# A change to a kernel

A Trainium2 kernel in Tile. Each change is traced through the code before it is run; then its result is given, and at the end why.

## The inputs

From the reference program:

~~~python
D_MODEL = 2048
BATCH = 1
SEQ = 512
DEPTH = 1
N_MIXERS = 2
GRID_W = 64
N_HEADS = 16
HEAD_DIM = D_MODEL // N_HEADS
WIN_H_MAX = 8
WIN_W = 16
CONV_WIDTH = 31
D_FF = 4 * D_MODEL
N_CONV_LAYERS = (DEPTH + N_MIXERS - 1) // N_MIXERS
N_NA_LAYERS = DEPTH // N_MIXERS
NORM_EPS = 1e-5
kernel_name = "hybrid_conformer_natten_encoder"
_drawn_inputs = setup_inputs
def setup_inputs(seed: int = 0) -> dict:
    key = jax.random.key(seed)
    ks = jax.random.split(key, 24)
    def nrm(k, shape, scale):
        return jax.random.normal(k, shape, jnp.float32) * scale
    d = D_MODEL
    return {
        "x": nrm(ks[0], (BATCH, SEQ, d), 1.0),
        "norm_mix_g": 1.0 + nrm(ks[1], (DEPTH, d), 0.02),
        "norm_ffn_g": 1.0 + nrm(ks[2], (DEPTH, d), 0.02),
        "final_norm_g": 1.0 + nrm(ks[3], (d,), 0.02),
        "conv_w_pw1": nrm(ks[4], (N_CONV_LAYERS, d, 2 * d), d ** -0.5),
        "conv_b_pw1": nrm(ks[5], (N_CONV_LAYERS, 2 * d), 0.02),
        "conv_w_dw": nrm(ks[6], (N_CONV_LAYERS, CONV_WIDTH, d), CONV_WIDTH ** -0.5),
        "conv_b_dw": nrm(ks[7], (N_CONV_LAYERS, d), 0.02),
        "conv_ln_g": 1.0 + nrm(ks[8], (N_CONV_LAYERS, d), 0.02),
        "conv_ln_b": nrm(ks[9], (N_CONV_LAYERS, d), 0.02),
        "conv_w_pw2": nrm(ks[10], (N_CONV_LAYERS, d, d), d ** -0.5),
        "conv_b_pw2": nrm(ks[11], (N_CONV_LAYERS, d), 0.02),
        "na_w_qkv": nrm(ks[12], (N_NA_LAYERS, d, 3 * d), d ** -0.5),
        "na_b_qkv": nrm(ks[13], (N_NA_LAYERS, 3 * d), 0.02),
        "na_rpb": nrm(ks[14], (N_NA_LAYERS, N_HEADS, 2 * WIN_H_MAX - 1, 2 * WIN_W - 1), 0.1),
        "na_w_o": nrm(ks[15], (N_NA_LAYERS, d, d), d ** -0.5),
        "na_b_o": nrm(ks[16], (N_NA_LAYERS, d), 0.02),
        "ffn_w_up": nrm(ks[17], (DEPTH, d, D_FF), d ** -0.5),
        "ffn_w_down": nrm(ks[18], (DEPTH, D_FF, d), D_FF ** -0.5),
    }
def setup_inputs(seed=0):
    import zlib
    import numpy as np
    out = dict(_drawn_inputs(seed))
    spreads = {}
    factors = {'norm_mix_g': 4.394,
     'norm_ffn_g': 3.32,
     'final_norm_g': 8.683,
     'conv_b_pw1': 4.394,
     'conv_ln_g': 4.199,
     'conv_ln_b': 4.88,
     'conv_b_pw2': 3.203,
     'conv_b_dw': 7.13}
    for name, (base, spread) in spreads.items():
        noise = np.random.default_rng([zlib.crc32(name.encode()), seed]).standard_normal(out[name].shape)
        drawn = base * np.exp(spread * noise) if base else spread * noise
        out[name] = __import__('jax').numpy.asarray(drawn.astype(out[name].dtype))
    for name, factor in factors.items():
        out[name] = (out[name] * factor).astype(out[name].dtype)
    return out
~~~

## The kernel

This version passes the check below.

~~~python
from contextlib import ExitStack
import concourse.bass as bass
import concourse.tile as tile
from concourse import mybir
from concourse.masks import make_identity
from concourse._compat import with_exitstack
F32 = mybir.dt.float32
F32R = mybir.dt.float32r
AF = mybir.ActivationFunctionType
ALU = mybir.AluOpType
PSUM = bass.MemoryType.PSUM
P = 128
T = 512
D = 2048
DFF = 8192
NK = D // P
CW = 31
HALF = CW // 2
UW = T + CW - 1
EPS = 1e-5
C_GMIX, C_GFFN, C_GFIN, C_BA, C_BG, C_BDW, C_LNG, C_LNB, C_BPW2 = (16 * i for i in range(9))
HT = T // 2
EDGE = HT + 16
POOL_TAPS = [5] * 14 + [10]
LAST_POOL, LAST_PE = (4, 4), (4, 14)
PE_TAPS = max(LAST_PE)
PRE = 2
PRO_PIECES = 2
SHIFT_FROM = 4
WARM = 16
FF_CHUNK = 1024
FIN_POOL = (3, 7)
@with_exitstack
def conformer_layer(ctx: ExitStack, tc: tile.TileContext, xT, vecs, wdw, w1, w2, wup, wdn, outT):
    nc = tc.nc
    const = ctx.enter_context(tc.tile_pool(name="const", bufs=1))
    acts = ctx.enter_context(tc.tile_pool(name="acts", bufs=1))
    wpool = ctx.enter_context(tc.tile_pool(name="wpool", bufs=4))
    pp = ctx.enter_context(tc.tile_pool(name="pp", bufs=4, space=PSUM))
    vec = const.tile([P, 144], F32, name="vec")
    wd = const.tile([P, NK, CW], F32, name="wd")
    ones = const.tile([P, P], F32, name="ones")
    nc.vector.memset(ones, 1.0)
    ident = const.tile([P, P], F32, name="ident")
    make_identity(nc, ident)
    tiny = const.tile([P, 1], F32, name="tiny")
    nc.scalar.activation(out=tiny, in_=ones[:, 0:1], func=AF.Sigmoid)
    nmean = const.tile([P, P], F32, name="nmean")
    nc.vector.memset(nmean, -1.0 / P)
    mhalf = const.tile([P, 4], F32, name="mhalf")
    nc.vector.memset(mhalf, -0.5)
    def col(base, k):
        return vec[:, base + k : base + k + 1]
    pieces = []
    w1v = w1.rearrange("(k p) (s c) -> p s k c", p=P, s=2)
    for j in range(NK):
        for k in range(0, NK, 4):
            pieces.append((w1v[:, :, k : k + 4, j * P : (j + 1) * P], [P, 2, 4, P]))
    n_p1 = len(pieces)
    def wide(w, r0, c0):
        pieces.append((w[r0 : r0 + 2 * P, c0 : c0 + 512].rearrange("(k p) c -> p k c", p=P), [P, 2, 512]))
    for g in range(4):
        for k in range(0, NK, 2):
            wide(w2, k * P, g * 512)
    for c in range(DFF // FF_CHUNK):
        for g in range(FF_CHUNK // 512):
            for k in range(0, NK, 2):
                wide(wup, k * P, c * FF_CHUNK + g * 512)
        for g in range(4):
            for k in range(0, FF_CHUNK // P, 2):
                wide(wdn, c * FF_CHUNK + k * P, g * 512)
    raws, prepped = {}, {}
    state = {"raw": 0, "prep": 0}
    def fetch(upto):
        while state["raw"] < min(upto, len(pieces)):
            i = state["raw"]
            src, shape = pieces[i]
            r = wpool.tile(shape, F32, tag="wr", name=f"wr{i}")
            if len(shape) == 4:
                for s in range(2):
                    nc.sync.dma_start(out=r[:, s], in_=src[:, s])
            else:
                nc.sync.dma_start(out=r, in_=src)
            raws[i] = r
            state["raw"] += 1
    def prep(upto):
        fetch(upto + 2)
        while state["prep"] < min(upto, len(pieces)):
            i = state["prep"]
            shape = pieces[i][1]
            r = raws.pop(i)
            hi = wpool.tile(shape, F32R, tag="wh", name=f"wh{i}")
            lo = wpool.tile(shape, F32R, tag="wl", name=f"wl{i}")
            eng = nc.gpsimd if PRO_PIECES <= i < n_p1 + 2 else nc.vector
            for sl in (slice(0, 1), slice(1, 2)) if i == 0 else (slice(0, 2),):
                nc.scalar.copy(out=hi[:, sl], in_=r[:, sl])
                eng.tensor_tensor(out=lo[:, sl], in0=r[:, sl], in1=hi[:, sl].bitcast(F32), op=ALU.subtract)
            prepped[i] = (hi, lo)
            state["prep"] += 1
    def mm3(out, wh, wl, xh, xl, start, stop, **kw):
        nc.tensor.matmul(out, lhsT=wh, rhs=xh, start=start, stop=False, **kw)
        nc.tensor.matmul(out, lhsT=wh, rhs=xl, start=False, stop=False, **kw)
        nc.tensor.matmul(out, lhsT=wl, rhs=xh, start=False, stop=stop, **kw)
    def bank(tag, name):
        return pp.tile([P, T], F32, tag=tag, name=name)
    def spread(r, name, pool, out=None):
        n = r.shape[1]
        dg = pool.tile([P, n, P], F32, tag=f"diag{n}", name=f"dg_{name}", bufs=1)
        nc.vector.tensor_tensor(
            out=dg,
            in0=ident[:, None, :].to_broadcast([P, n, P]),
            in1=r[:, :, None].to_broadcast([P, n, P]),
            op=ALU.mult,
        )
        if out is None:
            out = bank("x", f"sp_{name}")[:, 0 : n * P]
        nc.tensor.matmul(out, lhsT=ones, rhs=dg.rearrange("p a b -> p (a b)"), start=True, stop=True)
        return out
    def colsum(b, c0, parts, t0, n, first, last):
        for i, part in enumerate(parts):
            for t in range(n):
                nc.tensor.matmul(
                    b[:, c0 + t : c0 + t + 1],
                    lhsT=part[:, t0 + t * P : t0 + (t + 1) * P],
                    rhs=ones[:, 0:1],
                    start=first and i == 0 and t == 0,
                    stop=last and i == len(parts) - 1,
                    skip_group_check=True,
                )
    def rms_scale(parts, name, pool, t0=0, n=4):
        b = bank("x", f"cs_{name}")
        colsum(b, 0, parts, t0, n, True, True)
        ms = pool.tile([P, n], F32, tag=f"ms{n}", name=f"ms_{name}", bufs=2)
        nc.vector.tensor_scalar(out=ms, in0=b[:, 0:n], scalar1=1.0 / D, scalar2=EPS, op0=ALU.mult, op1=ALU.add)
        r = pool.tile([P, n], F32, tag=f"rr{n}", name=f"rr_{name}", bufs=2)
        nc.gpsimd.tensor_tensor(out=r, in0=ms, in1=mhalf[:, 0:n], op=ALU.pow)
        return spread(r, name, pool)
    p1 = ExitStack()
    ph1 = p1.enter_context(tc.tile_pool(name="ph1", bufs=2, reuse_waits="tile"))
    warm = bank("x", "warm")
    for _ in range(WARM):
        nc.tensor.matmul(warm[:, 0:P], lhsT=ones, rhs=ones, start=True, stop=True)
    xg = [ph1.tile([P, 4, T], F32, tag=f"v{g}", name=f"x{g}", bufs=1) for g in range(4)]
    def load_x(k, n):
        nc.sync.dma_start(
            out=xg[k // 4][:, k % 4 : k % 4 + n, :],
            in_=xT[k * P : (k + n) * P].rearrange("(k p) t -> p k t", p=P),
        )
    nc.scalar.dma_start(out=vec, in_=vecs)
    load_x(0, 1)
    fetch(1)
    load_x(1, 1)
    load_x(2, 2)
    load_x(4, 2)
    fetch(2)
    load_x(6, 2)
    load_x(8, 4)
    fetch(3)
    load_x(12, 4)
    fetch(4)
    nc.sync.dma_start(out=wd, in_=wdw)
    ubuf = [ph1.tile([P, UW], F32, tag=f"u{i}", name=f"u{i}", bufs=1) for i in range(3)]
    for u in ubuf:
        nc.gpsimd.memset(u[:, 0:HALF], 0.0)
        nc.gpsimd.memset(u[:, HALF + T : UW], 0.0)
    def x_of(k):
        return xg[k // 4][:, k % 4, :]
    def split_scaled(pool, tag, name, src, g):
        hi = pool.tile([P, T], F32R, tag=tag[0], name=f"{name}h", bufs=1)
        lo = pool.tile([P, T], F32R, tag=tag[1], name=f"{name}l", bufs=1)
        nc.scalar.activation(out=hi, in_=src, func=AF.Copy, scale=g)
        nc.vector.scalar_tensor_tensor(
            out=lo, in0=src, scalar=g, in1=hi.bitcast(F32), op0=ALU.mult, op1=ALU.subtract
        )
        return hi, lo
    ah, al = [None] * NK, [None] * NK
    ssp = bank("x", "ssx")
    ss = ph1.tile([P, T], F32, tag="S", name="ss", bufs=1)
    for k in range(NK):
        if k % 4 == 0:
            prep(k // 4 + 1)
        ah[k], al[k] = split_scaled(acts, (f"a{2 * k}", f"a{2 * k + 1}"), f"hx{k}", x_of(k), col(C_GMIX, k))
    for k in range(NK):
        sq = ph1.tile([P, T], F32, tag="sq", name=f"sqx{k}")
        if k % 2:
            nc.gpsimd.tensor_mul(out=sq, in0=x_of(k), in1=x_of(k))
        else:
            nc.scalar.activation(out=sq, in_=x_of(k), func=AF.Square)
        if k == 0:
            nc.vector.tensor_copy(out=ssp, in_=sq)
        else:
            nc.vector.tensor_add(out=ss if k == NK - 1 else ssp, in0=sq, in1=ssp)
    def pw1(j, t0=0, n=T, more=False):
        pa, pg = bank("mm", f"pa{j}_{t0}")[:, 0:n], bank("mm", f"pg{j}_{t0}")[:, 0:n]
        for k in range(0, NK, 4):
            i = 4 * j + k // 4
            prep(min(i + 4, n_p1))
            wh, wl = prepped[i] if more else prepped.pop(i)
            for kk in range(4):
                xh, xl = ah[k + kk][:, t0 : t0 + n], al[k + kk][:, t0 : t0 + n]
                for s, b in ((0, pa), (1, pg)):
                    mm3(b, wh[:, s, kk], wl[:, s, kk], xh, xl, k + kk == 0, k + kk == NK - 1)
        return pa, pg
    vg = [None] * 4
    box = {}
    def glu(j, pa, pg, t0=0):
        n = pa.shape[1]
        tg = ph1.tile([P, T], F32, tag="tg", name=f"tg{j}_{t0}", bufs=1)[:, 0:n]
        if j < PRE:
            nc.vector.tensor_mul(out=tg, in0=pg, in1=box["rmix"])
            pg = tg
        nc.scalar.activation(out=tg, in_=pg, func=AF.Sigmoid, bias=col(C_BG, j))
        if j == NK - 1 and t0:
            nc.scalar.activation(out=tiny, in_=tg[:, 0:1], func=AF.Silu)
        if j < PRE:
            ta = ph1.tile([P, T], F32, tag="ta", name=f"ta{j}", bufs=1)
            nc.vector.tensor_mul(out=ta, in0=pa, in1=box["rmix"])
            pa = ta
        nc.vector.scalar_tensor_tensor(
            out=ubuf[j % 3][:, HALF + t0 : HALF + t0 + n],
            in0=pa,
            scalar=col(C_BA, j),
            in1=tg,
            op0=ALU.add,
            op1=ALU.mult,
        )
    def conv(j, npool, npe=0, t0=0, n=T):
        u = ubuf[j % 3][:, t0 : t0 + n + CW - 1]
        pc = box["nkt"][:, t0 : t0 + n] if j >= SHIFT_FROM else None
        for c in range(npool):
            pm = ph1.tile([P, T], F32, tag="pm", name=f"pm{j}_{t0}_{c}", bufs=3)[:, 0:n]
            if c == 0:
                nc.scalar.activation(
                    out=pm, in_=u[:, 0:n], func=AF.Identity, scale=wd[:, j, 0:1], bias=col(C_BDW, j)
                )
            else:
                nc.scalar.activation(out=pm, in_=u[:, c : c + n], func=AF.Copy, scale=wd[:, j, c : c + 1])
            if pc is None:
                pc = pm
            else:
                pn = ph1.tile([P, T], F32, tag="pc", name=f"pc{j}_{t0}_{c}")[:, 0:n]
                nc.gpsimd.tensor_add(out=pn, in0=pc, in1=pm)
                pc = pn
        if npe:
            acce = bank("mm", f"acce{t0}")[:, 0:n]
            for i in range(npe):
                c = CW - 1 - i
                nc.tensor.matmul(acce, lhsT=box["dgw"][:, i], rhs=u[:, c : c + n], start=i == 0, stop=i == npe - 1)
        vt = ph1.tile([P, T], F32, tag="vt", name=f"vt{j}_{t0}")[:, 0:n]
        chain = [bank("x", f"acc{j}_{t0}{i}")[:, 0:n] for i in range(2)]
        end = CW - npe
        for c in range(npool, end):
            acc = chain[(c - npool) % 2]
            if c < npool + 2:
                nc.vector.tensor_scalar_mul(out=acc, in0=u[:, c : c + n], scalar1=wd[:, j, c : c + 1])
            else:
                nc.vector.scalar_tensor_tensor(
                    out=acc if c < end - 1 else vt,
                    in0=u[:, c : c + n],
                    scalar=wd[:, j, c : c + 1],
                    in1=acc,
                    op0=ALU.mult,
                    op1=ALU.add,
                )
        nc.vector.tensor_add(out=vt, in0=vt, in1=chain[(end - npool) % 2])
        if j % 4 == 0:
            vg[j // 4] = ph1.tile([P, 4, T], F32, tag=f"v{j // 4}", name=f"v{j // 4}", bufs=1)
        v = vg[j // 4][:, j % 4, t0 : t0 + n]
        if j == NK - 1:
            if npe:
                nc.vector.tensor_add(out=vt, in0=vt, in1=acce)
            nc.vector.tensor_add(out=v, in0=vt, in1=pc)
        else:
            nc.gpsimd.tensor_add(out=v, in0=vt, in1=pc)
    def shift():
        kb = bank("x", "kb")
        nc.tensor.matmul(kb, lhsT=nmean, rhs=vg[0][:, 0, :], start=True, stop=True)
        box["nkt"] = ph1.tile([P, T], F32, name="nkt", bufs=1)
        nc.scalar.copy(out=box["nkt"], in_=kb)
    def sums(j):
        v = vg[j // 4][:, j % 4, :]
        if j < SHIFT_FROM:
            nc.gpsimd.tensor_add(out=v, in0=v, in1=box["nkt"])
        sq = ph1.tile([P, T], F32, tag="sq", name=f"sq{j}")
        nc.scalar.activation(out=sq, in_=v, func=AF.Square)
        if j == 0:
            box["S"] = ph1.tile([P, T], F32, tag="S", name="S", bufs=1)
            box["Q"] = ph1.tile([P, T], F32, tag="Q", name="Q", bufs=1)
            nc.gpsimd.tensor_copy(out=box["S"], in_=v)
            nc.gpsimd.tensor_copy(out=box["Q"], in_=sq)
        else:
            nc.gpsimd.tensor_add(out=box["S"], in0=box["S"], in1=v)
            nc.gpsimd.tensor_add(out=box["Q"], in0=box["Q"], in1=sq)
    for j in range(NK - 1):
        banks = pw1(j)
        if j == 0:
            rbank = rms_scale([ss], "mix", ph1)
            box["rmix"] = ph1.tile([P, T], F32, name="rmix", bufs=1)
            nc.scalar.copy(out=box["rmix"], in_=rbank)
        if j == PRE - 1:
            for k in range(NK):
                t = ph1.tile([P, T], F32, tag="pm", name=f"xn{k}", bufs=3)
                nc.vector.tensor_mul(out=t, in0=x_of(k), in1=rbank)
                ah[k], al[k] = split_scaled(acts, (f"a{2 * k}", f"a{2 * k + 1}"), f"hn{k}", t, col(C_GMIX, k))
        glu(j, *banks)
        if j == 3:
            shift()
            for i in range(2):
                sums(i)
        if j >= 1:
            conv(j - 1, POOL_TAPS[j - 1])
            if j >= 3:
                sums(j - 1)
        if j == NK - 3:
            box["dgw"] = ph1.tile([P, PE_TAPS, P], F32, name="dgw", bufs=1)
            for i in range(PE_TAPS):
                c = CW - 1 - i
                nc.scalar.activation(out=box["dgw"][:, i], in_=ident, func=AF.Copy, scale=wd[:, NK - 1, c : c + 1])
    last = NK - 1
    halves = (0, HT)
    banks_a = pw1(last, 0, EDGE, more=True)
    conv(last - 1, POOL_TAPS[last - 1])
    sums(last - 1)
    banks_b = pw1(last, HT, HT)
    glu(last, *banks_a)
    conv(last, LAST_POOL[0], LAST_PE[0], 0, HT)
    glu(last, *(b[:, EDGE - HT : HT] for b in banks_b), EDGE)
    S, Q = box["S"], box["Q"]
    def ln_stats(h):
        t0 = halves[h]
        vlast = vg[last // 4][:, last % 4, :]
        sq = ph1.tile([P, T], F32, tag="sq", name=f"sql{h}")
        nc.scalar.activation(out=sq[:, t0 : t0 + HT], in_=vlast[:, t0 : t0 + HT], func=AF.Square)
        cb = bank("x", f"lnsum{h}")
        colsum(cb, 0, [S], t0, 2, True, False)
        colsum(cb, 2, [Q], t0, 2, False, False)
        colsum(cb, 0, [vlast], t0, 2, False, True)
        colsum(cb, 2, [sq], t0, 2, False, True)
        nmu = ph1.tile([P, 2], F32, name=f"nmu{h}", bufs=1)
        nc.vector.tensor_scalar_mul(out=nmu, in0=cb[:, 0:2], scalar1=-1.0 / D)
        m2 = ph1.tile([P, 2], F32, name=f"m2{h}", bufs=1)
        nc.vector.tensor_mul(out=m2, in0=nmu, in1=nmu)
        var = ph1.tile([P, 2], F32, name=f"var{h}", bufs=1)
        nc.vector.scalar_tensor_tensor(
            out=var, in0=cb[:, 2:4], scalar=1.0 / D, in1=m2, op0=ALU.mult, op1=ALU.subtract
        )
        nc.vector.tensor_scalar(out=var, in0=var, scalar1=0.0, scalar2=EPS, op0=ALU.max, op1=ALU.add)
        lnr = ph1.tile([P, 2], F32, name=f"lnr{h}", bufs=1)
        nc.gpsimd.tensor_tensor(out=lnr, in0=var, in1=mhalf[:, 0:2], op=ALU.pow)
        sb = bank("x", f"lnsp{h}")
        spread(nmu, f"mu{h}", ph1, sb[:, 0:HT])
        nc.scalar.copy(out=mus[:, t0 : t0 + HT], in_=sb[:, 0:HT])
        spread(lnr, f"lnr{h}", ph1, sb[:, HT:T])
        return sb[:, HT:T]
    sh, sl = [None] * NK, [None] * NK
    mus = ph1.tile([P, T], F32, tag="rmix2", name="mus", bufs=1)
    def ln(k, h, on_vector):
        tok = slice(halves[h], halves[h] + HT)
        v = vg[k // 4][:, k % 4, tok]
        t = ph1.tile([P, T], F32, tag="pc", name=f"lt{k}_{h}")[:, 0:HT]
        (nc.vector if on_vector else nc.gpsimd).tensor_add(out=t, in0=v, in1=mus[:, tok])
        t2 = ph1.tile([P, T], F32, tag="vt", name=f"lu{k}_{h}")[:, 0:HT]
        nc.vector.tensor_mul(out=t2, in0=t, in1=rstd[h])
        s = ph1.tile([P, T], F32, tag="pm", name=f"ls{k}_{h}", bufs=3)[:, 0:HT]
        nc.scalar.activation(out=s, in_=t2, func=AF.Silu, scale=col(C_LNG, k), bias=col(C_LNB, k))
        if h == 0:
            sh[k] = acts.tile([P, T], F32R, tag=f"a{2 * k}", name=f"sh{k}")
            sl[k] = acts.tile([P, T], F32R, tag=f"a{2 * k + 1}", name=f"sl{k}")
        nc.scalar.copy(out=sh[k][:, tok], in_=s)
        nc.vector.tensor_sub(out=sl[k][:, tok], in0=s, in1=sh[k][:, tok].bitcast(F32))
    rstd = [ln_stats(0)]
    conv(last, LAST_POOL[1], LAST_PE[1], HT, HT)
    prep(n_p1 + 4)
    for k in range(3):
        ln(k, 0, k < 2)
    rstd.append(ln_stats(1))
    for k in range(3, 8):
        ln(k, 0, False)
    for k in range(8):
        ln(k, 1, k < 2)
    for k in range(8, NK):
        for h in range(2):
            ln(k, h, False)
    p1.close()
    ph2 = ctx.enter_context(tc.tile_pool(name="ph2", bufs=2, reuse_waits="tile"))
    ng = {"n": 0}
    pi = {"i": n_p1}
    def group(nk, rows_hi, rows_lo, midway=None, split=0):
        tag = "mm" if ng["n"] % 2 == 0 else "x"
        n = ng["n"]
        ng["n"] += 1
        banks = [bank(tag, f"g{n}_{m}") for m in range(4)]
        i0 = pi["i"]
        pi["i"] += nk // 2
        spans = [(h * HT, HT, p) for h in range(2) for p in range(split)]
        spans += [(0, T, p) for p in range(split, nk // 2)]
        for t0, w, p in spans:
            prep(i0 + p + 3)
            if midway is not None and p == nk // 4:
                midway()
            wh, wl = prepped[i0 + p]
            tok = slice(t0, t0 + w)
            order = [(kk, m) for kk in range(2) for m in range(4)]
            if w < T:
                order = [(kk, m) for m in range(4) for kk in range(2)]
            for kk, m in order:
                k = 2 * p + kk
                c = slice(m * P, (m + 1) * P)
                mm3(
                    banks[m][:, tok],
                    wh[:, kk, c],
                    wl[:, kk, c],
                    rows_hi[k][:, tok],
                    rows_lo[k][:, tok],
                    k == 0 and t0 == 0,
                    k == nk - 1,
                    skip_group_check=split > 0,
                )
        return banks
    hT = [ph2.tile([P, 4, T], F32, tag=f"h{g}", name=f"h{g}", bufs=1) for g in range(4)]
    for g in range(4):
        nc.sync.dma_start(out=hT[g], in_=xT[g * 4 * P : (g + 1) * 4 * P].rearrange("(k p) t -> p k t", p=P))
    gh, gl = [], []
    Q2 = ph2.tile([P, T], F32, tag="Q2", name="Q2", bufs=1)
    for g in range(4):
        banks = group(NK, sh, sl, split=4 if g == 0 else 0)
        for m in range(4):
            k = 4 * g + m
            h = hT[g][:, m, :]
            nc.vector.scalar_tensor_tensor(
                out=h, in0=banks[m], scalar=col(C_BPW2, k), in1=h, op0=ALU.add, op1=ALU.add
            )
            if g < 3:
                hi, lo = split_scaled(ph2, (f"b{2 * k}", f"b{2 * k + 1}"), f"g{k}", h, col(C_GFFN, k))
            else:
                hi, lo = split_scaled(acts, (f"a{16 + 2 * m}", f"a{17 + 2 * m}"), f"g{k}", h, col(C_GFFN, k))
            gh.append(hi)
            gl.append(lo)
            sq = ph2.tile([P, T], F32, tag="sq", name=f"sqh{k}")
            nc.scalar.activation(out=sq, in_=h, func=AF.Square)
            if k == 0:
                nc.gpsimd.tensor_copy(out=Q2, in_=sq)
            else:
                nc.gpsimd.tensor_add(out=Q2, in0=Q2, in1=sq)
    r2 = const.tile([P, T], F32, name="r2")
    def ffn_scale():
        nc.scalar.copy(out=r2, in_=rms_scale([Q2], "ffn", ph2))
    n_chunks = DFF // FF_CHUNK
    kc = FF_CHUNK // P
    Q3 = ph2.tile([P, T], F32, tag="Q2", name="Q3", bufs=1)
    for c in range(n_chunks):
        zh, zl = [], []
        for g in range(kc // 4):
            banks = group(NK, gh, gl, ffn_scale if c == 0 and g == 0 else None)
            for m in range(4):
                k = 4 * g + m
                t = acts.tile([P, T], F32, tag=f"a{24 + k % 3}", name=f"zt{c}_{k}")
                nc.vector.scalar_tensor_tensor(
                    out=t, in0=banks[m], scalar=0.0, in1=r2, op0=ALU.max, op1=ALU.mult
                )
                z = acts.tile([P, T], F32, tag=f"a{27 + k % 3}", name=f"z{c}_{k}")
                nc.scalar.activation(out=z, in_=t, func=AF.Square)
                hi = acts.tile([P, T], F32R, tag=f"a{2 * k}", name=f"zh{c}_{k}")
                lo = acts.tile([P, T], F32R, tag=f"a{2 * k + 1}", name=f"zl{c}_{k}")
                nc.scalar.copy(out=hi, in_=z)
                nc.vector.tensor_sub(out=lo, in0=z, in1=hi.bitcast(F32))
                zh.append(hi)
                zl.append(lo)
        for g in range(4):
            end = c == n_chunks - 1
            tail = end and g == 3
            banks = group(kc, zh, zl, split=kc // 2 if tail else 0)
            for t0, w in ((0, HT), (HT, HT)) if tail else ((0, T),):
                tok = slice(t0, t0 + w)
                parts = [Q3]
                for m in range(4):
                    k = 4 * g + m
                    h = hT[g][:, m, tok]
                    nc.vector.tensor_add(out=h, in0=h, in1=banks[m][:, tok])
                    if end:
                        sq = ph2.tile([P, T], F32, tag=f"b{k}", name=f"sqo{k}_{t0}", bufs=1)
                        nc.scalar.activation(out=sq[:, tok], in_=h, func=AF.Square)
                        nc.scalar.activation(out=h, in_=h, func=AF.Copy, scale=col(C_GFIN, k))
                        if t0:
                            parts.append(sq)
                        elif k == 0:
                            nc.vector.tensor_copy(out=Q3[:, tok], in_=sq[:, tok])
                        else:
                            nc.vector.tensor_add(out=Q3[:, tok], in0=Q3[:, tok], in1=sq[:, tok])
                if not tail:
                    continue
                rf = rms_scale(parts, f"fin{t0}", ph2, t0, 2)
                rfs = ph2.tile([P, T], F32, tag="sq", name=f"rfs{t0}")[:, 0:HT]
                nc.scalar.copy(out=rfs, in_=rf)
                for gg in range(4):
                    for k2 in range(0, 4, 2):
                        h2 = hT[gg][:, k2 : k2 + 2, tok]
                        if 2 * gg + k2 // 2 in FIN_POOL:
                            nc.gpsimd.tensor_mul(out=h2, in0=h2, in1=rfs[:, None, :].to_broadcast([P, 2, HT]))
                        else:
                            nc.vector.tensor_mul(out=h2, in0=h2, in1=rf[:, None, :].to_broadcast([P, 2, HT]))
                    nc.sync.dma_start(
                        out=outT[4 * gg * P : 4 * (gg + 1) * P, tok].rearrange("(k p) t -> p k t", p=P),
                        in_=hT[gg][:, :, tok],
                    )
def kernel(**inputs):
    import numpy as np
    import concourse.bacc as bacc
    from concourse.bass_utils import run_bass_kernel_spmd
    a = {k: np.asarray(v) for k, v in inputs.items()}
    def cols(v):
        return v.reshape(-1, P).T
    arrays = {
        "xT": np.ascontiguousarray(a["x"][0].T),
        "vecs": np.ascontiguousarray(
            np.concatenate(
                [
                    cols(a["norm_mix_g"][0]),
                    cols(a["norm_ffn_g"][0]),
                    cols(a["final_norm_g"]),
                    cols(a["conv_b_pw1"][0]),
                    cols(a["conv_b_dw"][0]),
                    cols(a["conv_ln_g"][0]),
                    cols(a["conv_ln_b"][0]),
                    cols(a["conv_b_pw2"][0]),
                ],
                axis=1,
            )
        ),
        "wdw": np.ascontiguousarray(a["conv_w_dw"][0].reshape(CW, NK, P).transpose(2, 1, 0)),
        "w1": np.ascontiguousarray(a["conv_w_pw1"][0]),
        "w2": np.ascontiguousarray(a["conv_w_pw2"][0]),
        "wup": np.ascontiguousarray(a["ffn_w_up"][0]),
        "wdn": np.ascontiguousarray(a["ffn_w_down"][0]),
    }
    nc = bacc.Bacc("TRN2", target_bir_lowering=False, num_devices=1)
    args = [
        nc.dram_tensor(n, v.shape, mybir.dt.from_np(v.dtype), kind="ExternalInput").ap() for n, v in arrays.items()
    ]
    out = nc.dram_tensor("outT", (D, T), F32, kind="ExternalOutput").ap()
    with tile.TileContext(nc, schedule_with_timeline_sim=True) as tc:
        conformer_layer(tc, *args, out)
    r = run_bass_kernel_spmd(nc, [arrays], core_ids=[0])
    return np.ascontiguousarray(r.results[0]["outT"].T)[None]
~~~

## The check

Each version is built for the chip and then run in the instruction-level simulator with its race detector on. The run must end, and the outputs must be finite and agree with the reference within bounds. A version can fail by a data race, a semaphore race, a deadlock, NaN or inf, wrong values, a read of memory that it has not written, or a refusal by the build. The simulator fills memory that was never written with NaN and refuses most reads of bytes that still belong to an earlier tile. Tile gives a tile its slot at its first write; tiles of one tag take their slots in the order in which the code first writes them, while other ready work may be reordered; a deadlock over slots is found when the kernel is built. The race detector takes semaphore waits and drains, with what follows from them, as order. Queue order serves between TensorE's matmuls and transposes, except in the row-tile case below; on another engine it does not order a compute instruction's write after an earlier compute instruction's read, whatever the distance. It also counts as data races, when nothing orders them, two engines on one PSUM bank and 32-partition quadrant, reads included; two matmuls from different row tiles of one tiling mode into one bank and quadrant; and two Pool instructions in which different Q7 cores both read or both write the same 16 partitions, the cores being counted from each operand's start partition. A wait on an engine's compute instruction covers its earlier compute instructions. Most reads of SBUF or PSUM bytes last written under another tensor's name are refused, padding included.

## Change 1, to the kernel above

~~~diff
--- before.py
+++ after.py
@@ -25,9 +25,14 @@
 LAST_POOL, LAST_PE = (4, 4), (4, 14)
 PE_TAPS = max(LAST_PE)
 PRE = 2
-PRO_PIECES = 2
+SQ_ENG = "APAAAPAAAPAAAPAA"
+PRO_PIECES = 4
 SHIFT_FROM = 4
-WARM = 16
+WARM = 12
+X_AT = (1, 3, 6)
+PE_AT = (4, 9, 11)
+LN_FIRST = 3
+LN_AT = ((0, 2), (0, 3), (HT, 0))
 FF_CHUNK = 1024
 FIN_POOL = (3, 7)
 @with_exitstack
@@ -36,7 +41,8 @@
     const = ctx.enter_context(tc.tile_pool(name="const", bufs=1))
     acts = ctx.enter_context(tc.tile_pool(name="acts", bufs=1))
     wpool = ctx.enter_context(tc.tile_pool(name="wpool", bufs=4))
-    pp = ctx.enter_context(tc.tile_pool(name="pp", bufs=4, space=PSUM))
+    pp = ctx.enter_context(tc.tile_pool(name="pp", bufs=1, space=PSUM))
+    ctx.enter_context(tc.manual_schedule(engines={mybir.EngineType.PE}))
     vec = const.tile([P, 144], F32, name="vec")
     wd = const.tile([P, NK, CW], F32, name="wd")
     ones = const.tile([P, P], F32, name="ones")
@@ -101,9 +107,10 @@
         nc.tensor.matmul(out, lhsT=wh, rhs=xh, start=start, stop=False, **kw)
         nc.tensor.matmul(out, lhsT=wh, rhs=xl, start=False, stop=False, **kw)
         nc.tensor.matmul(out, lhsT=wl, rhs=xh, start=False, stop=stop, **kw)
+    banks_of = {"mm": 4, "x": 3, "y": 1}
     def bank(tag, name):
-        return pp.tile([P, T], F32, tag=tag, name=name)
-    def spread(r, name, pool, out=None):
+        return pp.tile([P, T], F32, tag=tag, name=name, bufs=banks_of[tag])
+    def spread(r, name, pool, out=None, tag="x"):
         n = r.shape[1]
         dg = pool.tile([P, n, P], F32, tag=f"diag{n}", name=f"dg_{name}", bufs=1)
         nc.vector.tensor_tensor(
@@ -113,7 +120,7 @@
             op=ALU.mult,
         )
         if out is None:
-            out = bank("x", f"sp_{name}")[:, 0 : n * P]
+            out = bank(tag, f"sp_{name}")[:, 0 : n * P]
         nc.tensor.matmul(out, lhsT=ones, rhs=dg.rearrange("p a b -> p (a b)"), start=True, stop=True)
         return out
     def colsum(b, c0, parts, t0, n, first, last):
@@ -127,17 +134,17 @@
                     stop=last and i == len(parts) - 1,
                     skip_group_check=True,
                 )
-    def rms_scale(parts, name, pool, t0=0, n=4):
-        b = bank("x", f"cs_{name}")
+    def rms_sum(parts, name, pool, t0=0, n=4, tag="x"):
+        b = bank(tag, f"cs_{name}")
         colsum(b, 0, parts, t0, n, True, True)
         ms = pool.tile([P, n], F32, tag=f"ms{n}", name=f"ms_{name}", bufs=2)
         nc.vector.tensor_scalar(out=ms, in0=b[:, 0:n], scalar1=1.0 / D, scalar2=EPS, op0=ALU.mult, op1=ALU.add)
         r = pool.tile([P, n], F32, tag=f"rr{n}", name=f"rr_{name}", bufs=2)
         nc.gpsimd.tensor_tensor(out=r, in0=ms, in1=mhalf[:, 0:n], op=ALU.pow)
-        return spread(r, name, pool)
+        return r
     p1 = ExitStack()
     ph1 = p1.enter_context(tc.tile_pool(name="ph1", bufs=2, reuse_waits="tile"))
-    warm = bank("x", "warm")
+    warm = bank("y", "warm")
     for _ in range(WARM):
         nc.tensor.matmul(warm[:, 0:P], lhsT=ones, rhs=ones, start=True, stop=True)
     xg = [ph1.tile([P, 4, T], F32, tag=f"v{g}", name=f"x{g}", bufs=1) for g in range(4)]
@@ -180,23 +187,25 @@
         if k % 4 == 0:
             prep(k // 4 + 1)
         ah[k], al[k] = split_scaled(acts, (f"a{2 * k}", f"a{2 * k + 1}"), f"hx{k}", x_of(k), col(C_GMIX, k))
-    for k in range(NK):
-        sq = ph1.tile([P, T], F32, tag="sq", name=f"sqx{k}")
-        if k % 2:
-            nc.gpsimd.tensor_mul(out=sq, in0=x_of(k), in1=x_of(k))
+        sq = ph1.tile([P, T], F32, tag=("sq", "vt", "pc")[k % 3], name=f"sqx{k}")
+        eng = SQ_ENG[k]
+        if eng == "A":
+            nc.scalar.activation(out=sq, in_=x_of(k), func=AF.Square)
         else:
-            nc.scalar.activation(out=sq, in_=x_of(k), func=AF.Square)
+            (nc.gpsimd if eng == "P" else nc.vector).tensor_mul(out=sq, in0=x_of(k), in1=x_of(k))
         if k == 0:
             nc.vector.tensor_copy(out=ssp, in_=sq)
         else:
             nc.vector.tensor_add(out=ss if k == NK - 1 else ssp, in0=sq, in1=ssp)
-    def pw1(j, t0=0, n=T, more=False):
+    def pw1(j, t0=0, n=T, more=False, hooks=None):
         pa, pg = bank("mm", f"pa{j}_{t0}")[:, 0:n], bank("mm", f"pg{j}_{t0}")[:, 0:n]
         for k in range(0, NK, 4):
             i = 4 * j + k // 4
             prep(min(i + 4, n_p1))
             wh, wl = prepped[i] if more else prepped.pop(i)
             for kk in range(4):
+                if hooks and k + kk in hooks:
+                    hooks[k + kk]()
                 xh, xl = ah[k + kk][:, t0 : t0 + n], al[k + kk][:, t0 : t0 + n]
                 for s, b in ((0, pa), (1, pg)):
                     mm3(b, wh[:, s, kk], wl[:, s, kk], xh, xl, k + kk == 0, k + kk == NK - 1)
@@ -224,9 +233,9 @@
             op0=ALU.add,
             op1=ALU.mult,
         )
-    def conv(j, npool, npe=0, t0=0, n=T):
+    def conv(j, npool, t0=0, n=T, npe=0):
         u = ubuf[j % 3][:, t0 : t0 + n + CW - 1]
-        pc = box["nkt"][:, t0 : t0 + n] if j >= SHIFT_FROM else None
+        pc = None
         for c in range(npool):
             pm = ph1.tile([P, T], F32, tag="pm", name=f"pm{j}_{t0}_{c}", bufs=3)[:, 0:n]
             if c == 0:
@@ -241,46 +250,59 @@
                 pn = ph1.tile([P, T], F32, tag="pc", name=f"pc{j}_{t0}_{c}")[:, 0:n]
                 nc.gpsimd.tensor_add(out=pn, in0=pc, in1=pm)
                 pc = pn
-        if npe:
-            acce = bank("mm", f"acce{t0}")[:, 0:n]
-            for i in range(npe):
-                c = CW - 1 - i
-                nc.tensor.matmul(acce, lhsT=box["dgw"][:, i], rhs=u[:, c : c + n], start=i == 0, stop=i == npe - 1)
         vt = ph1.tile([P, T], F32, tag="vt", name=f"vt{j}_{t0}")[:, 0:n]
-        chain = [bank("x", f"acc{j}_{t0}{i}")[:, 0:n] for i in range(2)]
+        if n < T:
+            b = bank("x", f"acc{j}_{t0}")
+            chain = [b[:, 0:n], b[:, n : 2 * n]]
+        else:
+            chain = [bank("x", f"acc{j}_{i}") for i in range(2)]
         end = CW - npe
         for c in range(npool, end):
             acc = chain[(c - npool) % 2]
-            if c < npool + 2:
+            src = acc
+            if c == npool and j >= SHIFT_FROM:
+                src = box["kb"][:, t0 : t0 + n]
+            elif c < npool + 2:
                 nc.vector.tensor_scalar_mul(out=acc, in0=u[:, c : c + n], scalar1=wd[:, j, c : c + 1])
-            else:
-                nc.vector.scalar_tensor_tensor(
-                    out=acc if c < end - 1 else vt,
-                    in0=u[:, c : c + n],
-                    scalar=wd[:, j, c : c + 1],
-                    in1=acc,
-                    op0=ALU.mult,
-                    op1=ALU.add,
-                )
+                continue
+            nc.vector.scalar_tensor_tensor(
+                out=acc if c < end - 1 else vt,
+                in0=u[:, c : c + n],
+                scalar=wd[:, j, c : c + 1],
+                in1=src,
+                op0=ALU.mult,
+                op1=ALU.add,
+            )
         nc.vector.tensor_add(out=vt, in0=vt, in1=chain[(end - npool) % 2])
-        if j % 4 == 0:
+        if j % 4 == 0 and t0 == 0:
             vg[j // 4] = ph1.tile([P, 4, T], F32, tag=f"v{j // 4}", name=f"v{j // 4}", bufs=1)
         v = vg[j // 4][:, j % 4, t0 : t0 + n]
-        if j == NK - 1:
-            if npe:
-                nc.vector.tensor_add(out=vt, in0=vt, in1=acce)
-            nc.vector.tensor_add(out=v, in0=vt, in1=pc)
-        else:
+        if j < NK - 1:
             nc.gpsimd.tensor_add(out=v, in0=vt, in1=pc)
+            return
+        nc.vector.tensor_add(out=vt, in0=vt, in1=pc)
+        def merge():
+            nc.vector.tensor_add(out=v, in0=vt, in1=acce[:, t0 : t0 + n])
+        return merge
+    def conv_pe(acce, t0, n, i0, i1, npe):
+        u = ubuf[(NK - 1) % 3]
+        for i in range(i0, i1):
+            c = CW - 1 - i
+            nc.tensor.matmul(
+                acce[:, t0 : t0 + n],
+                lhsT=box["dgw"][:, i],
+                rhs=u[:, t0 + c : t0 + c + n],
+                start=i == 0,
+                stop=i == npe - 1,
+                skip_group_check=True,
+            )
     def shift():
-        kb = bank("x", "kb")
-        nc.tensor.matmul(kb, lhsT=nmean, rhs=vg[0][:, 0, :], start=True, stop=True)
-        box["nkt"] = ph1.tile([P, T], F32, name="nkt", bufs=1)
-        nc.scalar.copy(out=box["nkt"], in_=kb)
+        box["kb"] = bank("y", "kb")
+        nc.tensor.matmul(box["kb"], lhsT=nmean, rhs=vg[0][:, 0, :], start=True, stop=True)
     def sums(j):
         v = vg[j // 4][:, j % 4, :]
         if j < SHIFT_FROM:
-            nc.gpsimd.tensor_add(out=v, in0=v, in1=box["nkt"])
+            nc.vector.tensor_add(out=v, in0=v, in1=box["kb"])
         sq = ph1.tile([P, T], F32, tag="sq", name=f"sq{j}")
         nc.scalar.activation(out=sq, in_=v, func=AF.Square)
         if j == 0:
@@ -291,17 +313,26 @@
         else:
             nc.gpsimd.tensor_add(out=box["S"], in0=box["S"], in1=v)
             nc.gpsimd.tensor_add(out=box["Q"], in0=box["Q"], in1=sq)
+    def x_sum():
+        with tc.high_priority():
+            box["rr"] = rms_sum([ss], "mix", ph1)
+    def x_scale():
+        with tc.high_priority():
+            box["rbank"] = spread(box["rr"], "mix", ph1)
+            box["rmix"] = ph1.tile([P, T], F32, name="rmix", bufs=1)
+            nc.scalar.copy(out=box["rmix"], in_=box["rbank"])
     for j in range(NK - 1):
-        banks = pw1(j)
-        if j == 0:
-            rbank = rms_scale([ss], "mix", ph1)
-            box["rmix"] = ph1.tile([P, T], F32, name="rmix", bufs=1)
-            nc.scalar.copy(out=box["rmix"], in_=rbank)
+        banks = pw1(j, hooks={X_AT[1]: x_sum, X_AT[2]: x_scale} if j == X_AT[0] else None)
+        if j < PRE - 1:
+            held = banks
+            continue
         if j == PRE - 1:
             for k in range(NK):
                 t = ph1.tile([P, T], F32, tag="pm", name=f"xn{k}", bufs=3)
-                nc.vector.tensor_mul(out=t, in0=x_of(k), in1=rbank)
+                nc.vector.tensor_mul(out=t, in0=x_of(k), in1=box["rbank"])
                 ah[k], al[k] = split_scaled(acts, (f"a{2 * k}", f"a{2 * k + 1}"), f"hn{k}", t, col(C_GMIX, k))
+            if PRE == 2:
+                glu(0, *held)
         glu(j, *banks)
         if j == 3:
             shift()
@@ -322,45 +353,49 @@
     conv(last - 1, POOL_TAPS[last - 1])
     sums(last - 1)
     banks_b = pw1(last, HT, HT)
+    S, Q = box["S"], box["Q"]
+    acce = bank("x", "acce")
     glu(last, *banks_a)
-    conv(last, LAST_POOL[0], LAST_PE[0], 0, HT)
+    merge = conv(last, LAST_POOL[0], 0, HT, LAST_PE[0])
+    conv_pe(acce, 0, HT, 0, LAST_PE[0], LAST_PE[0])
+    merge()
     glu(last, *(b[:, EDGE - HT : HT] for b in banks_b), EDGE)
-    S, Q = box["S"], box["Q"]
+    def ln_sums(h):
+        colsum(cols, 4 * h, [S], halves[h], 2, h == 0, False)
+        colsum(cols, 4 * h + 2, [Q], halves[h], 2, False, False)
     def ln_stats(h):
         t0 = halves[h]
         vlast = vg[last // 4][:, last % 4, :]
         sq = ph1.tile([P, T], F32, tag="sq", name=f"sql{h}")
         nc.scalar.activation(out=sq[:, t0 : t0 + HT], in_=vlast[:, t0 : t0 + HT], func=AF.Square)
-        cb = bank("x", f"lnsum{h}")
-        colsum(cb, 0, [S], t0, 2, True, False)
-        colsum(cb, 2, [Q], t0, 2, False, False)
-        colsum(cb, 0, [vlast], t0, 2, False, True)
-        colsum(cb, 2, [sq], t0, 2, False, True)
+        colsum(cols, 4 * h, [vlast], t0, 2, False, True)
+        colsum(cols, 4 * h + 2, [sq], t0, 2, False, True)
+        c = cols[:, 4 * h : 4 * h + 4]
+        m2 = ph1.tile([P, 2], F32, name=f"m2{h}", bufs=1)
         nmu = ph1.tile([P, 2], F32, name=f"nmu{h}", bufs=1)
-        nc.vector.tensor_scalar_mul(out=nmu, in0=cb[:, 0:2], scalar1=-1.0 / D)
-        m2 = ph1.tile([P, 2], F32, name=f"m2{h}", bufs=1)
+        nc.vector.tensor_scalar_mul(out=nmu, in0=c[:, 0:2], scalar1=-1.0 / D)
         nc.vector.tensor_mul(out=m2, in0=nmu, in1=nmu)
         var = ph1.tile([P, 2], F32, name=f"var{h}", bufs=1)
         nc.vector.scalar_tensor_tensor(
-            out=var, in0=cb[:, 2:4], scalar=1.0 / D, in1=m2, op0=ALU.mult, op1=ALU.subtract
+            out=var, in0=c[:, 2:4], scalar=1.0 / D, in1=m2, op0=ALU.mult, op1=ALU.subtract
         )
         nc.vector.tensor_scalar(out=var, in0=var, scalar1=0.0, scalar2=EPS, op0=ALU.max, op1=ALU.add)
         lnr = ph1.tile([P, 2], F32, name=f"lnr{h}", bufs=1)
         nc.gpsimd.tensor_tensor(out=lnr, in0=var, in1=mhalf[:, 0:2], op=ALU.pow)
-        sb = bank("x", f"lnsp{h}")
-        spread(nmu, f"mu{h}", ph1, sb[:, 0:HT])
-        nc.scalar.copy(out=mus[:, t0 : t0 + HT], in_=sb[:, 0:HT])
-        spread(lnr, f"lnr{h}", ph1, sb[:, HT:T])
-        return sb[:, HT:T]
+        return nmu, lnr
+    def ln_mean(h, nmu):
+        b = rstd[:, HT:T] if h == 0 else cols[:, HT:T]
+        spread(nmu, f"mu{h}", ph1, b)
+        nc.scalar.copy(out=mus[:, halves[h] : halves[h] + HT], in_=b)
     sh, sl = [None] * NK, [None] * NK
-    mus = ph1.tile([P, T], F32, tag="rmix2", name="mus", bufs=1)
+    mus = ph1.tile([P, T], F32, name="mus", bufs=1)
     def ln(k, h, on_vector):
         tok = slice(halves[h], halves[h] + HT)
         v = vg[k // 4][:, k % 4, tok]
         t = ph1.tile([P, T], F32, tag="pc", name=f"lt{k}_{h}")[:, 0:HT]
         (nc.vector if on_vector else nc.gpsimd).tensor_add(out=t, in0=v, in1=mus[:, tok])
         t2 = ph1.tile([P, T], F32, tag="vt", name=f"lu{k}_{h}")[:, 0:HT]
-        nc.vector.tensor_mul(out=t2, in0=t, in1=rstd[h])
+        nc.vector.tensor_mul(out=t2, in0=t, in1=rstd[:, tok])
         s = ph1.tile([P, T], F32, tag="pm", name=f"ls{k}_{h}", bufs=3)[:, 0:HT]
         nc.scalar.activation(out=s, in_=t2, func=AF.Silu, scale=col(C_LNG, k), bias=col(C_LNB, k))
         if h == 0:
@@ -368,36 +403,54 @@
             sl[k] = acts.tile([P, T], F32R, tag=f"a{2 * k + 1}", name=f"sl{k}")
         nc.scalar.copy(out=sh[k][:, tok], in_=s)
         nc.vector.tensor_sub(out=sl[k][:, tok], in0=s, in1=sh[k][:, tok].bitcast(F32))
-    rstd = [ln_stats(0)]
-    conv(last, LAST_POOL[1], LAST_PE[1], HT, HT)
+    npe = LAST_PE[1]
+    merge = conv(last, LAST_POOL[1], HT, HT, npe)
+    rstd = bank("x", "rstd")
+    cols = bank("y", "cols")
+    conv_pe(acce, HT, HT, 0, PE_AT[0], npe)
+    ln_sums(0)
+    ln_sums(1)
+    conv_pe(acce, HT, HT, PE_AT[0], PE_AT[1], npe)
+    with tc.high_priority():
+        nmu, lnr = ln_stats(0)
+    conv_pe(acce, HT, HT, PE_AT[1], PE_AT[2], npe)
+    with tc.high_priority():
+        ln_mean(0, nmu)
+    conv_pe(acce, HT, HT, PE_AT[2], npe, npe)
+    with tc.high_priority():
+        spread(lnr, "lnr0", ph1, rstd[:, 0:HT])
+        for k in range(LN_FIRST):
+            ln(k, 0, k < 2)
+    merge()
     prep(n_p1 + 4)
-    for k in range(3):
-        ln(k, 0, k < 2)
-    rstd.append(ln_stats(1))
-    for k in range(3, 8):
+    for k in range(LN_FIRST, 8):
         ln(k, 0, False)
-    for k in range(8):
-        ln(k, 1, k < 2)
-    for k in range(8, NK):
-        for h in range(2):
-            ln(k, h, False)
-    p1.close()
-    ph2 = ctx.enter_context(tc.tile_pool(name="ph2", bufs=2, reuse_waits="tile"))
+    def second_sums():
+        box["b"] = ln_stats(1)
+    def second_mean():
+        ln_mean(1, box["b"][0])
+    def second_scale():
+        spread(box["b"][1], "lnr1", ph1, rstd[:, HT:T])
+        for k in range(8):
+            ln(k, 1, k < 2)
+        for k in range(8, NK):
+            for h in range(2):
+                ln(k, h, False)
+        p1.close()
     ng = {"n": 0}
     pi = {"i": n_p1}
-    def group(nk, rows_hi, rows_lo, midway=None, split=0):
-        tag = "mm" if ng["n"] % 2 == 0 else "x"
+    def group(nk, rows_hi, rows_lo, hooks=None, split=0):
         n = ng["n"]
         ng["n"] += 1
-        banks = [bank(tag, f"g{n}_{m}") for m in range(4)]
+        banks = box["banks"] = [bank("mm" if n % 2 == 0 else "xxxy"[m], f"g{n}_{m}") for m in range(4)]
         i0 = pi["i"]
         pi["i"] += nk // 2
         spans = [(h * HT, HT, p) for h in range(2) for p in range(split)]
         spans += [(0, T, p) for p in range(split, nk // 2)]
         for t0, w, p in spans:
             prep(i0 + p + 3)
-            if midway is not None and p == nk // 4:
-                midway()
+            if hooks and (t0, p) in hooks:
+                hooks[t0, p]()
             wh, wl = prepped[i0 + p]
             tok = slice(t0, t0 + w)
             order = [(kk, m) for kk in range(2) for m in range(4)]
@@ -417,13 +470,21 @@
                     skip_group_check=split > 0,
                 )
         return banks
-    hT = [ph2.tile([P, 4, T], F32, tag=f"h{g}", name=f"h{g}", bufs=1) for g in range(4)]
+    hT = []
+    gh, gl = [], []
+    Q2 = None
     for g in range(4):
-        nc.sync.dma_start(out=hT[g], in_=xT[g * 4 * P : (g + 1) * 4 * P].rearrange("(k p) t -> p k t", p=P))
-    gh, gl = [], []
-    Q2 = ph2.tile([P, T], F32, tag="Q2", name="Q2", bufs=1)
-    for g in range(4):
-        banks = group(NK, sh, sl, split=4 if g == 0 else 0)
+        hooks = {}
+        if g == 0:
+            hooks = {LN_AT[0]: second_sums, LN_AT[1]: second_mean, LN_AT[2]: second_scale}
+        banks = group(NK, sh, sl, hooks, split=4 if g == 0 else 0)
+        if g == 0:
+            ph2 = ctx.enter_context(tc.tile_pool(name="ph2", bufs=2, reuse_waits="tile"))
+            for i in range(4):
+                t = ph2.tile([P, 4, T], F32, tag=f"h{i}", name=f"h{i}", bufs=1)
+                nc.sync.dma_start(out=t, in_=xT[i * 4 * P : (i + 1) * 4 * P].rearrange("(k p) t -> p k t", p=P))
+                hT.append(t)
+            Q2 = ph2.tile([P, T], F32, tag="Q2", name="Q2", bufs=1)
         for m in range(4):
             k = 4 * g + m
             h = hT[g][:, m, :]
@@ -443,15 +504,18 @@
             else:
                 nc.gpsimd.tensor_add(out=Q2, in0=Q2, in1=sq)
     r2 = const.tile([P, T], F32, name="r2")
+    def ffn_sum():
+        box["rr"] = rms_sum([Q2], "ffn", ph2)
     def ffn_scale():
-        nc.scalar.copy(out=r2, in_=rms_scale([Q2], "ffn", ph2))
+        nc.scalar.copy(out=r2, in_=spread(box["rr"], "ffn", ph2))
+    ffn_hooks = {(0, 3): ffn_sum, (0, 5): ffn_scale}
     n_chunks = DFF // FF_CHUNK
     kc = FF_CHUNK // P
     Q3 = ph2.tile([P, T], F32, tag="Q2", name="Q3", bufs=1)
     for c in range(n_chunks):
         zh, zl = [], []
         for g in range(kc // 4):
-            banks = group(NK, gh, gl, ffn_scale if c == 0 and g == 0 else None)
+            banks = group(NK, gh, gl, ffn_hooks if c == 0 and g == 0 else None)
             for m in range(4):
                 k = 4 * g + m
                 t = acts.tile([P, T], F32, tag=f"a{24 + k % 3}", name=f"zt{c}_{k}")
@@ -468,41 +532,59 @@
                 zl.append(lo)
         for g in range(4):
             end = c == n_chunks - 1
-            tail = end and g == 3
-            banks = group(kc, zh, zl, split=kc // 2 if tail else 0)
-            for t0, w in ((0, HT), (HT, HT)) if tail else ((0, T),):
-                tok = slice(t0, t0 + w)
-                parts = [Q3]
-                for m in range(4):
-                    k = 4 * g + m
-                    h = hT[g][:, m, tok]
-                    nc.vector.tensor_add(out=h, in0=h, in1=banks[m][:, tok])
-                    if end:
-                        sq = ph2.tile([P, T], F32, tag=f"b{k}", name=f"sqo{k}_{t0}", bufs=1)
-                        nc.scalar.activation(out=sq[:, tok], in_=h, func=AF.Square)
-                        nc.scalar.activation(out=h, in_=h, func=AF.Copy, scale=col(C_GFIN, k))
-                        if t0:
-                            parts.append(sq)
-                        elif k == 0:
-                            nc.vector.tensor_copy(out=Q3[:, tok], in_=sq[:, tok])
-                        else:
-                            nc.vector.tensor_add(out=Q3[:, tok], in0=Q3[:, tok], in1=sq[:, tok])
-                if not tail:
-                    continue
-                rf = rms_scale(parts, f"fin{t0}", ph2, t0, 2)
-                rfs = ph2.tile([P, T], F32, tag="sq", name=f"rfs{t0}")[:, 0:HT]
-                nc.scalar.copy(out=rfs, in_=rf)
-                for gg in range(4):
-                    for k2 in range(0, 4, 2):
-                        h2 = hT[gg][:, k2 : k2 + 2, tok]
-                        if 2 * gg + k2 // 2 in FIN_POOL:
-                            nc.gpsimd.tensor_mul(out=h2, in0=h2, in1=rfs[:, None, :].to_broadcast([P, 2, HT]))
-                        else:
-                            nc.vector.tensor_mul(out=h2, in0=h2, in1=rf[:, None, :].to_broadcast([P, 2, HT]))
-                    nc.sync.dma_start(
-                        out=outT[4 * gg * P : 4 * (gg + 1) * P, tok].rearrange("(k p) t -> p k t", p=P),
-                        in_=hT[gg][:, :, tok],
-                    )
+            if end and g == 3:
+                break
+            banks = group(kc, zh, zl)
+            for m in range(4):
+                k = 4 * g + m
+                h = hT[g][:, m, :]
+                nc.vector.tensor_add(out=h, in0=h, in1=banks[m])
+                if end:
+                    sq = ph2.tile([P, T], F32, tag=f"b{k}", name=f"sqo{k}", bufs=1)
+                    nc.scalar.activation(out=sq, in_=h, func=AF.Square)
+                    nc.scalar.activation(out=h, in_=h, func=AF.Copy, scale=col(C_GFIN, k))
+                    if k == 0:
+                        nc.vector.tensor_copy(out=Q3, in_=sq)
+                    else:
+                        nc.vector.tensor_add(out=Q3, in0=Q3, in1=sq)
+    sqs = [ph2.tile([P, T], F32, tag=f"b{12 + m}", name=f"sqo{12 + m}", bufs=1) for m in range(4)]
+    def finish(t0):
+        tok = slice(t0, t0 + HT)
+        for m in range(4):
+            h = hT[3][:, m, tok]
+            nc.vector.tensor_add(out=h, in0=h, in1=box["banks"][m][:, tok])
+            nc.scalar.activation(out=sqs[m][:, tok], in_=h, func=AF.Square)
+            nc.scalar.activation(out=h, in_=h, func=AF.Copy, scale=col(C_GFIN, 12 + m))
+            if t0 == 0:
+                nc.vector.tensor_add(out=Q3[:, tok], in0=Q3[:, tok], in1=sqs[m][:, tok])
+    def fin_sum(t0=0):
+        box["rr"] = rms_sum([Q3] if t0 == 0 else [Q3] + sqs, f"fin{t0}", ph2, t0, 2, "mm")
+    def fin_scale(t0=0):
+        tok = slice(t0, t0 + HT)
+        rf = spread(box["rr"], f"fin{t0}", ph2, tag="mm")
+        rfs = ph2.tile([P, T], F32, tag="sq", name=f"rfs{t0}")[:, 0:HT]
+        nc.scalar.copy(out=rfs, in_=rf)
+        for gg in range(4):
+            for k2 in range(0, 4, 2):
+                h2 = hT[gg][:, k2 : k2 + 2, tok]
+                if 2 * gg + k2 // 2 in FIN_POOL:
+                    nc.gpsimd.tensor_mul(out=h2, in0=h2, in1=rfs[:, None, :].to_broadcast([P, 2, HT]))
+                else:
+                    nc.vector.tensor_mul(out=h2, in0=h2, in1=rf[:, None, :].to_broadcast([P, 2, HT]))
+            nc.sync.dma_start(
+                out=outT[4 * gg * P : 4 * (gg + 1) * P, tok].rearrange("(k p) t -> p k t", p=P),
+                in_=hT[gg][:, :, tok],
+            )
+    group(
+        kc,
+        zh,
+        zl,
+        {(HT, 0): lambda: finish(0), (HT, 2): fin_sum, (HT, 3): fin_scale},
+        split=kc // 2,
+    )
+    finish(HT)
+    fin_sum(HT)
+    fin_scale(HT)
 def kernel(**inputs):
     import numpy as np
     import concourse.bacc as bacc
~~~

### Trace

**Step 1. Hunks in order.**
- Constants: `SQ_ENG`, `X_AT`, `PE_AT`, `LN_FIRST` and `LN_AT` are new; `PRO_PIECES` is 4 and `WARM` 12.
- `pp` gets `bufs=1`, with per-tag counts in `banks_of`; PE is put under `manual_schedule`.
- `spread` takes a tag; `rms_scale` becomes `rms_sum`.
- Squares of x use the tags sq/vt/pc; `pw1` gets hooks.
- `conv`: kb seeds a PSUM chain, half-width chains share a bank, and `merge` and `conv_pe` are split out.
- `shift`, `sums`: kb stays in PSUM tag y and nkt goes.
- The main loop delays `glu(0)`; the LN stages use `cols` and `rstd`.
- `group` gets hooks and tags "xxxy"; ph2 opens after group 0.
- FFN scale and final scale are hooked into groups.

**Step 2. PSUM total.** `banks_of = {"mm": 4, "x": 3, "y": 1}` gives 8 banks of [P,512] fp32 at 2 KiB, and the Trainium skill gives 8 banks per partition. It fits exactly. In SBUF nkt (2 KiB) goes and mus keeps one slot, so no growth needs a sum.

**Step 3. Start: is ss complete and rmix written before use?** `SQ_ENG` has 16 letters. k=0 copies sq into ssp, k=1..14 add in place, and k=15 writes ss. Tags rotate sq, vt, pc with two slots each, and each square has one reader. At j=0 `held = banks; continue` keeps pa0 and pg0. At j=1 the other two mm slots are taken; before k=3 `x_sum` runs, and before k=6 `x_scale`. x order is ssx, cs_mix, sp_mix: three slots. `rmix` is written in the hook, before `glu(0, *held)`. pa2 waits for glu(0), which needs only matmuls already earlier on PE. No cycle.

**Step 4. Are ah/al overwritten too early?** The `hn` tiles reuse tags a0..a31 after both pw1(0) and pw1(1) have been traced with the `hx` tiles, and rmix scales exactly those two trips. The values agree with `PRE = 2`.

**Step 5. kb lifetime.** `box["kb"] = bank("y", "kb")` is written at j=3 from vg[0][:,0], which conv(0) produced at j=1. sums(0..3) add it on Vector, one PSUM input each. conv(4) onward: c=npool goes through `src = box["kb"]` into `scalar_tensor_tensor`, where in1 is PSUM and in0 is SBUF, so the limit of one PSUM tensor input holds. c=npool+1 does `tensor_scalar_mul` and `continue`; later taps use their own acc. For j<4 the first two taps multiply. The last tap writes vt, and `chain[(end - npool) % 2]` is the other chain. For j=15, half 0: npool 4, end 27, 23 taps, the last on chain 0, added chain 1. Half 1: end 17, 13 taps, the same parity. The shift enters once, formerly by pc, now by the chain.

**Step 6. Bounds on the last channel.** `glu` half a fills u[15:287]. conv half 0 reads up to c=26, u[26:282]; `conv_pe` reads c=30..27, up to 286. The second glu fills u[287:527] from banks_b[:,16:256]. Half 1 reads up to 256+30+256=542=UW, where the edge was zeroed by memset. All bytes are written.

**Step 7. Can x and y slots wedge against the fixed PE order?** First writes in tag x: acc14_0, acc14_1, acc15_0 (Vector precedes conv_pe), acce, acc15_256, rstd. acc15_0 ends with conv half 0; acce lives through the second merge; acc15_256 ends in its conv. At most three are live when rstd is first written in `ln_mean(0)`. Tag y: cols waits for kb, whose last reader is the first chain tap of conv half 1, which depends on banks_b, ahead on PE, and on the glu that reads them. The chain closes without a loop.

**Step 8. vt slots.** vt15_256 is held until the second `merge()`, which the code places after three high-priority ln calls. lu0_0 takes the other slot; lu1_0 may wait for either. Does merge need any ln? It reads vt and acce only, and conv_pe's last taps precede `spread(lnr...)` on PE. Vector is not in the manual set, so merge can go ahead.

**Step 9. Accumulation bits in cols, rstd, acce.** `colsum(cols, 0, [S], 0, 2, True, False)` starts with one `first_mm`, clearing the bank; columns 1..7 then find clear bits and overwrite, per the Trainium skill's PSUM page. Later vlast and sq sums add. `ln_mean(1)` puts a start into cols[:,256:512], but only after `ln_stats(1)` has finished columns 4..7; the bits, not data, are cleared. The acce half 1 start follows the completed half 0, whose data remains. rstd is written by single start-and-stop products. S and Q hold j=0..14 before ln_sums, and vlast and sq add j=15.

**Step 10. Same-bank readers.** `spread(box["b"][1], "lnr1", ph1, rstd[:, HT:T])` writes while ln(0..7, 0) reads rstd[:,0:HT]. Those reads precede it in code, and Tile serialises same-bank pairs of two engines within a tensor. They depend on nothing later on PE, so the wait ends.

**Step 11. Group 0 hooks.** Spans run (0,0)..(0,3), (256,0)..(256,3), then full p=4..7. Hooks fall at (0,2), (0,3), (256,0). First-half trips need sh[0..7] half 0: traced. Before (256,0) the hook writes half 1 of 0..7 and all of 8..15, and `rows_hi` is the same list `sh`, so p=4 finds sh[8]. `p1.close()` then follows the last ph1 access, and ph2 opens later. Piece 68's wh slot waits for piece 64's last read at (256,0), which does not need piece 68.

**Step 12. Group 1 and FFN.** g1 takes x,x,x,y; rstd, acce and cols have their last readers before it in code. cs_ffn at (0,3) of group 4 needs Q2 and the x slots of group 3, both from that epilogue, not from group 4. r2 is written at p=5, before group 4's epilogue.

**Step 13. Final group.** Groups number 4+48=52; n=51 is odd, so it uses xxxy, and `fin_sum`/`fin_scale` use mm, freed by group 50's epilogue. `finish(0)` runs after four half-0 trips complete all eight k, reading `box["banks"]`, which was set at group entry. Half 1 starts with start=False on bits left clear, so it overwrites. Q3 half 0 gets sqs; half 1 sums `[Q3] + sqs`. Both halves of sqs are written before that read, and h tiles are scaled by C_GFIN once per half. Correct.

**Step 14. Forecast.** `manual_schedule` and `high_priority` are builder calls whose inner code is not printed. The riskiest new access is the PE write into rstd[:,HT:T] beside Vector reads of its other half; Tile's same-bank serialisation, with the reads of ln(0..7, 0) earlier in code, closes it. No slot cycle, unwritten read or value change was found, so the version is expected to pass; the remaining doubt is slot waits under the fixed PE order.

Verdict before the run: it passes the check (chance of passing: 84 in 100).

### Result

The version passed the check.

## Why change 1 passed

A near version deadlocked:

~~~text
DeadlockException: Deadlock detected!
Tile cs_fin0_13647 (needed by I-13648, InstMatmult from kernel.py::129) is waiting for a slot of tag 'x' of pool 'pp' (bufs=3); all of that tag's slots are held by g51_0_13475, g51_1_13476, g51_2_13477.
If the tiles on a line above must be live at the same time, raise bufs= for their tag or give some of them another tag.
  line 620, in kernel: with tile.TileContext(nc, schedule_with_timeline_sim=True) as tc:
~~~

From that version to this one (the hunks that bear on the fault; 5 others are left out):

~~~diff
--- before.py
+++ after.py
@@ -111,5 +111,5 @@
     def bank(tag, name):
         return pp.tile([P, T], F32, tag=tag, name=name, bufs=banks_of[tag])
-    def spread(r, name, pool, out=None):
+    def spread(r, name, pool, out=None, tag="x"):
         n = r.shape[1]
         dg = pool.tile([P, n, P], F32, tag=f"diag{n}", name=f"dg_{name}", bufs=1)
@@ -121,5 +121,5 @@
         )
         if out is None:
-            out = bank("x", f"sp_{name}")[:, 0 : n * P]
+            out = bank(tag, f"sp_{name}")[:, 0 : n * P]
         nc.tensor.matmul(out, lhsT=ones, rhs=dg.rearrange("p a b -> p (a b)"), start=True, stop=True)
         return out
@@ -135,6 +135,6 @@
                     skip_group_check=True,
                 )
-    def rms_sum(parts, name, pool, t0=0, n=4):
-        b = bank("x", f"cs_{name}")
+    def rms_sum(parts, name, pool, t0=0, n=4, tag="x"):
+        b = bank(tag, f"cs_{name}")
         colsum(b, 0, parts, t0, n, True, True)
         ms = pool.tile([P, n], F32, tag=f"ms{n}", name=f"ms_{name}", bufs=2)
@@ -556,8 +559,8 @@
                 nc.vector.tensor_add(out=Q3[:, tok], in0=Q3[:, tok], in1=sqs[m][:, tok])
     def fin_sum(t0=0):
-        box["rr"] = rms_sum([Q3] if t0 == 0 else [Q3] + sqs, f"fin{t0}", ph2, t0, 2)
+        box["rr"] = rms_sum([Q3] if t0 == 0 else [Q3] + sqs, f"fin{t0}", ph2, t0, 2, "mm")
     def fin_scale(t0=0):
         tok = slice(t0, t0 + HT)
-        rf = spread(box["rr"], f"fin{t0}", ph2)
+        rf = spread(box["rr"], f"fin{t0}", ph2, tag="mm")
         rfs = ph2.tile([P, T], F32, tag="sq", name=f"rfs{t0}")[:, 0:HT]
         nc.scalar.copy(out=rfs, in_=rf)
~~~

It holds because the last group never competes with its own hooks for PSUM slots. There are 4 + 8 × 6 = 52 groups, so the last is n=51. `bank("mm" if n % 2 == 0 else "xxxy"[m], ...)` gives it all three x slots and the y slot, and `finish` reads them until the end.

`fin_sum` and `fin_scale` run inside that group, at `(HT, 2)` and `(HT, 3)`, and each takes a bank. Here they pass "mm". Group 50 held those four slots, and its epilogue adds read them before group 51 in code. The four final tiles (sum and spread, twice) therefore fit.

The near version took those banks from tag x, which its lines `bank("x", ...)` in `spread` and `rms_sum` fixed. Its message names `cs_fin0_13647`, waiting on x with all slots held by `g51_0`, `g51_1` and `g51_2`. Those banks still awaited half-1 matmuls on PE. The code puts them behind the colsum product, and PE is under `manual_schedule`, so neither could go first.

The rule is slot occupancy within a tag (code and message). Tile found it while building, so no program resulted. The simulator pass settles nothing about the chip.

The trace in hindsight. Step 13 decided it: n=51 is odd, takes "xxxy", and "`fin_sum`/`fin_scale` use mm, freed by group 50's epilogue". That is the very conflict that the near version's message reports. Recounted: 52 groups, 8 banks, taps 23 and 13, and the bound 256+30+256=542 all agree. Step 14 ranked the rstd bank as riskiest, though the slot tag in step 13 was the closer risk; it did leave "slot waits under the fixed PE order" as the open doubt, and the pass settles that doubt for this build. Step 14 also left `manual_schedule` unseen and said so.

To carry over. When side work is hooked into a group of matmuls whose PE order is fixed, count the slots of each PSUM tag that the group itself holds at the hook, and give the hook's banks a tag whose holders were all read earlier.
